# A change to a kernel

A Trainium2 kernel in Tile for eight cores. Each change is traced through the code before it is run; then its result is given, and at the end why.

## The inputs

From the reference program:

~~~python
D_MODEL = 1024
BATCH = 1
SEQ = 512
DEPTH = 1
ATTN_HEADS = 8
ATTN_KV_GROUPS = 2
HEAD_DIM = 64
IDX_HEADS = 4
IDX_DIM = 64
TOPK_MAX = 256
Q_BLOCK = 128
NUM_BUCKETS = 32
MAX_DISTANCE = 128
HGRN_HEADS = 4
HGRN_DIM = 128
HGRN_CHUNK = 64
CONV_W = 512
CONV_K = 3
D_FF = 4 * D_MODEL
ATTN_W = ATTN_HEADS * HEAD_DIM
KV_W = ATTN_KV_GROUPS * HEAD_DIM
HGRN_W = HGRN_HEADS * HGRN_DIM
N_BRANCH = 3
EPS = 1e-6
SPLITS = (ATTN_W, KV_W, KV_W,
          IDX_HEADS * IDX_DIM, IDX_DIM, IDX_HEADS,
          HGRN_W, HGRN_W, HGRN_W, HGRN_W,
          CONV_W, CONV_W, CONV_W,
          N_BRANCH * D_MODEL)
D_IN_PROJ = sum(SPLITS)
kernel_name = "hybrid_dsa_hgrn2_shortconv_block"
_drawn_inputs = setup_float32
def setup_float32(seed: int = 0) -> dict:
    key = jax.random.key(0)
    ks = jax.random.split(key, 16)
    f32 = jnp.float32
    def nrm(k, shape, scale):
        return jax.random.normal(k, shape, f32) * scale
    def gain(k, shape):
        return 1.0 + 0.02 * jax.random.normal(k, shape, f32)
    return {
        'x': nrm(ks[0], (BATCH, SEQ, D_MODEL), 1.0),
        'rel_bias': nrm(ks[1], (NUM_BUCKETS, ATTN_HEADS), 0.5),
        'hgrn_lb': nrm(ks[2], (DEPTH, HGRN_W), 1.0),
        'ln_mix_g': gain(ks[3], (DEPTH, D_MODEL)),
        'w_in': nrm(ks[4], (DEPTH, D_MODEL, D_IN_PROJ), D_MODEL ** -0.5),
        'q_norm_g': gain(ks[5], (DEPTH, HEAD_DIM)),
        'k_norm_g': gain(ks[6], (DEPTH, HEAD_DIM)),
        'hgrn_norm_g': gain(ks[7], (DEPTH, HGRN_DIM)),
        'conv_w': nrm(ks[8], (DEPTH, CONV_K, CONV_W), CONV_K ** -0.5),
        'w_up_attn': nrm(ks[9], (DEPTH, ATTN_W, D_MODEL), ATTN_W ** -0.5),
        'w_up_hgrn': nrm(ks[10], (DEPTH, HGRN_W, D_MODEL), HGRN_W ** -0.5),
        'w_up_conv': nrm(ks[11], (DEPTH, CONV_W, D_MODEL), CONV_W ** -0.5),
        'w_out': nrm(ks[12], (DEPTH, D_MODEL, D_MODEL), D_MODEL ** -0.5),
        'ln_mlp_g': gain(ks[13], (DEPTH, D_MODEL)),
        'w_mlp_up': nrm(ks[14], (DEPTH, D_MODEL, D_FF), D_MODEL ** -0.5),
        'w_mlp_down': nrm(ks[15], (DEPTH, D_FF, D_MODEL), D_FF ** -0.5),
    }
def setup_float32(seed=0):
    import zlib
    import numpy as np
    out = dict(_drawn_inputs(seed))
    spreads = {}
    factors = {'q_norm_g': 8.0, 'k_norm_g': 8.0, 'hgrn_norm_g': 8.0, 'ln_mlp_g': 3.287, 'rel_bias': 5.199}
    for name, (base, spread) in spreads.items():
        noise = np.random.default_rng([zlib.crc32(name.encode()), seed]).standard_normal(out[name].shape)
        drawn = base * np.exp(spread * noise) if base else spread * noise
        out[name] = __import__('jax').numpy.asarray(drawn.astype(out[name].dtype))
    for name, factor in factors.items():
        out[name] = (out[name] * factor).astype(out[name].dtype)
    return out
def setup_inputs():
    return {k: jnp.asarray(v).astype(jnp.bfloat16) for k, v in setup_float32(0).items()}
~~~

## The kernel

This version passes the check below.

~~~python
import math
import numpy as np
import ml_dtypes
import concourse.bass as bass
from concourse import mybir
BF = mybir.dt.bfloat16
F32 = mybir.dt.float32
AF = mybir.ActivationFunctionType
ALU = mybir.AluOpType
AX = mybir.AxisListType
TAGS = {'z1': 'zA', 'z3': 'zA', 'z2': 'zB', 'lk': 'zB', 'oh': 'o2', 'D': 't10', 'hf': 'cj', 'j2': 'cj',
        'ksq': 'g2a', 'qf': 'g2b', 'qsq': 'g2c', 'ikf': 'g2d', 'tm0': 'g2b', 'tm1': 'g2c', 'tm2': 'g2d',
        'kn': 't4a', 'yar': 't4a', 'XK': 't4b', 'aT': 't4b', 'E': 't5', 'wc': 't6a', 'wt': 't6b',
        'x2g': 'bvs', 'yhs': 'hg', 'jo': 'th', 'h2': 's0', 'h2T': 'gt', 'mix': 'wk', 'widx': 't5',  'part0': 'hf32', 'part1': 'g2a', 'part2': 'hf32', 'part3': 'g2a',
        'fr0': 't6a', 'fr1': 't6b', 'fr2': 't5', 'fr3': 'XQ', 'rc0': 'rl0', 'rc1': 'rl1', 'rc2': 'lf', 'rc3': 'o2',
        'wa': 't16', 'wo': 't16', 'MR': 't10', 'yr': 't8c', 'u': 'ccs1', 'hhi': 'pe0', 'hlo': 'pe1', 'hTl': 'pe2', 'kf': 'k2', 'x2': 'k2',
        'rr0': 'zA', 'rr1': 'zB', 'wh': 't8c', 'h2r': 't8c'}
EPS = 1e-6
NEG = -1e30
ALL8 = ("core_a", "core_b", "hbm")
GRP = [list(range(8))]
def input_shard_spec():
    return {
        "x": (None, ALL8, None),
        "w_up_attn": (None, None, ALL8),
        "w_up_hgrn": (None, None, ALL8),
        "w_up_conv": (None, None, ALL8),
        "w_mlp_up": (None, None, ALL8),
        "w_mlp_down": (None, ALL8, None),
        "conv_w": (None, None, ("core_a", "core_b")),
    }
def _bucket(d):
    d = np.maximum(d, 0)
    df = np.maximum(d, 1).astype(np.float32)
    large = 16 + (np.log(df / np.float32(16)) / np.float32(math.log(8.0)) * np.float32(16)).astype(np.int32)
    large = np.minimum(large, 31)
    return np.where(d < 16, d, large)
def _consts():
    bf = ml_dtypes.bfloat16
    c = {}
    c["ident"] = np.eye(128, dtype=bf)
    j = np.arange(1024)
    oh = np.zeros((33, 1024), dtype=np.float32)
    b = _bucket(511 - j)
    for jj in range(512):
        oh[b[jj], jj] = 1.0
    oh[32, 512:] = 1.0
    c["oh"] = oh.astype(bf)
    q = np.arange(64)
    s = np.arange(256)
    cm = np.zeros((8, 128, 256), dtype=np.float32)
    for r in range(8):
        for hf in range(2):
            t = 64 * r + q
            cm[r, hf * 64:(hf + 1) * 64] = np.where((hf * 256 + s)[None, :] <= t[:, None], 0.0, NEG)
    core = np.zeros((8, 128, 264), dtype=np.float32)
    core[:, :, 0:256] = cm
    core[0::2, :, 256] = NEG
    c["core"] = core.astype(bf)
    rep = np.zeros((128, 2, 128), dtype=np.float32)
    for hf in range(2):
        for i in range(2):
            rep[hf * 64 + q, hf, i * 64 + q] = NEG
    rv = np.zeros((128, 128), dtype=np.float32)
    for i in range(2):
        rv[i * 64 + 63 - q, i * 64 + q] = 1.0
    m = np.zeros((128, 8, 128), dtype=np.float32)
    i = np.arange(128)
    for l in range(7):
        B = 128 >> l
        same = (i[:, None] // B) == (i[None, :] // B)
        m[:, l, :] = same & ((i[:, None] % B) < B // 2) & ((i[None, :] % B) >= B // 2)
    m[:, 7, :] = np.eye(128)
    pm = np.zeros((128, 2, 128), dtype=np.float32)
    for hf in range(2):
        for h2 in range(2):
            pm[hf * 64 + q, 0, h2 * 64 + q] = 1.0
    pm[q, 1, 64 + q] = 1.0
    pf = pm[:, 0, :].copy()
    sel = np.zeros((128, 4, 64), dtype=np.float32)
    for R in range(8):
        for t in range(4):
            for jj in range(16):
                sel[R * 16 + jj, t, 16 * t + jj] = 1.0
    c["cb"] = np.concatenate([pm.reshape(128, 256), rep.reshape(128, 256), rv, sel.reshape(128, 256), m.reshape(128, 1024)], axis=1).astype(bf)
    eye = np.eye(128, dtype=np.float32)
    c["cf"] = np.concatenate([pf, eye, eye[::-1], np.roll(eye, 64, axis=1)], axis=1)
    return c
def kernel(tc, ins, outs):
    nc = tc.nc
    pid = nc.partition_id()
    grp = pid // 2
    half = pid % 2
    C = {k: nc.inline_tensor(v, name="c_" + k) for k, v in _consts().items()}
    sb = tc.sbuf_pool(name="sb", bufs=1)
    pp = tc.psum_pool(name="pp", bufs=1)
    dr = tc.tile_pool(name="dr", bufs=1, space=bass.MemoryType.DRAM)
    V, A, P, T, S = nc.vector, nc.scalar, nc.gpsimd, nc.tensor, nc.sync
    RP = nc.gpsimd
    with sb as pool, pp as psum, dr as dpool, tc.manual_schedule():
        def t(shape, dt, name):
            return pool.tile(shape, dt, name=name, tag=TAGS.get(name, name))
        turn = list(range(8))
        def ps(shape=(128, 512), dt=F32, b=None):
            if b is None:
                b = turn.pop(0)
                turn.append(b)
            return psum.tile(list(shape), dt, name="ps", tag="bank%d" % b)
        def mm(out, lhsT, rhs, start=True, stop=True):
            T.matmul(out, lhsT=lhsT, rhs=rhs, start=start, stop=stop)
        def act(out, in_, func=AF.Copy, **kw):
            A.activation(out=out, in_=in_, func=func, **kw)
        def stt(out, in0, scalar, in1, op0, op1, eng=None):
            (eng or V).scalar_tensor_tensor(out=out, in0=in0, scalar=scalar, in1=in1, op0=op0, op1=op1)
        def tt(out, a, b, op, eng=None):
            (eng or V).tensor_tensor(out=out, in0=a, in1=b, op=op)
        def ts(out, a, s1, op0, eng=None, s2=None, op1=None):
            if op1 is None:
                (eng or V).tensor_scalar(out=out, in0=a, scalar1=s1, scalar2=None, op0=op0)
            else:
                (eng or V).tensor_scalar(out=out, in0=a, scalar1=s1, scalar2=s2, op0=op0, op1=op1)
        class Exchange:
            def __init__(self, stream, outs_):
                self.cm = tc.collective(replica_groups=GRP, shared_outs=outs_, sems=len(outs_), stream=stream)
                self.cc = self.cm.__enter__()
                self.free = list(self.cc.sems)
            def send(self, dst, src, **kw):
                recv = self.free.pop(0)
                inc = self.cc.remote_dma_broadcast_einops(dst, src, remote_sem=recv, **kw)
                self.cc.wait_inc(recv, inc, acquire=[dst])
            def close(self):
                self.cm.__exit__(None, None, None)
        W = ins["w_in"][0].rearrange("(a p) d -> p a d", p=128)
        X = ins["x"][0]
        ident = t([128, 128], BF, "ident")
        xc = t([128, 512], BF, "xc")
        g1 = t([128, 512], BF, "g1")
        g2 = t([128, 512], BF, "g2")
        cf = t([128, 4, 128], F32, "cf")
        pairf, identf, antif, swapf = (cf[:, n] for n in range(4))
        widx = t([128, 8, 324], BF, "widx")
        wa = t([128, 8, 768], BF, "wa")
        wh = t([128, 8, 4, 128], BF, "wh")
        rows = t([16, 128], BF, "rows")
        V.memset(rows[:], 0.0)
        dm = t([128, 512], BF, "dm")
        V.memset(dm[:], 0.0)
        def warm(n, b):
            p = ps(b=b)
            for _ in range(n):
                mm(p[:], dm[:, 0:128], dm[:])
        negh = t([128, 16], F32, "negh")
        V.memset(negh[:], -0.5)
        tiny = t([128, 16], F32, "tiny")
        act(tiny[:], negh[:], AF.Square)
        cfv = C["cf"][:].rearrange("p (a b) -> p a b", a=4)
        for ch in range(2):
            (S, P)[ch].dma_start(out=xc[ch * 64:(ch + 1) * 64, :], in_=X[:, ch * 512:(ch + 1) * 512])
        for ch in range(2):
            (S, P)[ch].dma_start(out=g1[ch * 64:(ch + 1) * 64, :], in_=ins["ln_mix_g"][0, ch * 512:(ch + 1) * 512].partition_broadcast(64))
        A.dma_start(out=cf[:, 0:1], in_=cfv[:, 0:1])
        A.dma_start(out=widx[:], in_=W[:, :, 768:1092])
        S.dma_start(out=ident[:], in_=C["ident"][:])
        def load_wh(n):
            S.dma_start(out=wh[:, :, n, :], in_=W[:, :, bass.ds(grp * 128 + (1092 + 512 * n), 128)])
        load_wh(1)
        oh = t([33, 1024], BF, "oh")
        rbx = t([33, 8], BF, "rbx")
        core = t([128, 264], BF, "core")
        V.memset(rbx[32:33, :], NEG)
        S.dma_start(out=oh[:], in_=C["oh"][:])
        S.dma_start(out=rbx[0:32, :], in_=ins["rel_bias"][:, :])
        S.dma_start(out=core[:], in_=C["core"][bass.ds(pid, 1)].rearrange("a p f -> (a p) f"))
        cmask = core[:, 0:256]
        S.dma_start(out=rows[8:11, :], in_=ins["conv_w"][0])
        S.dma_start(out=rows[13:14, :], in_=ins["hgrn_norm_g"][:, :])
        for n, nm in ((11, "q_norm_g"), (12, "k_norm_g")):
            S.dma_start(out=rows[n:n + 1, :].rearrange("a (b c) -> a b c", b=2), in_=ins[nm][:, :].unsqueeze(1).to_broadcast([1, 2, 64]))
        hrp = t([128, 9, 8, 64], BF, "hrp")
        P.memset(hrp[:, 0], 0.0)
        ika = t([128, 8, 2, 64], BF, "ika")
        kvr = t([128, 8, 4, 64], BF, "kvr")
        first = Exchange("in", [hrp[:, 1:9], ika[:], kvr[:]])
        onesf = t([128, 256], F32, "onesf")
        P.memset(onesf[:], 1.0)
        selm = t([128, 256], BF, "selm")
        qbd = t([128, 4, 128], BF, "qbd")
        P.memset(qbd[:], 0.0)
        def rpow(dst, src, n, parts=128, inv=1.0, eng=V):
            eng.tensor_scalar(out=dst, in0=src, scalar1=inv, scalar2=EPS, op0=ALU.mult, op1=ALU.add)
            tt(dst, dst, negh[0:parts, 0:n], ALU.pow, RP)
        def hx(k):
            return (k % 4) * 2 + k // 4
        ss1 = t([128, 1], F32, "ss1")
        r1 = t([128, 1], F32, "r1")
        j1 = t([128, 512], BF, "j2")
        act(j1[:], xc[:], AF.Square, accum_out=ss1[:])
        pss1 = ps((128, 1))
        mm(pss1[:], pairf, ss1[:])
        warm(4, 7)
        rpow(r1[:], pss1[:], 1, inv=1.0 / 1024)
        hf = t([128, 512], F32, "hf32")
        hhi = t([128, 512], BF, "hhi")
        hlo = t([128, 512], BF, "hlo")
        for ch in range(2):
            c = slice(ch * 256, (ch + 1) * 256)
            stt(hhi[:, c], xc[:, c], r1[:], g1[:, c], ALU.mult, ALU.mult)
        stt(hf[:], xc[:], r1[:], g1[:], ALU.mult, ALU.mult)
        tt(hlo[:], hf[:], hhi[:], ALU.subtract)
        hTo = t([128, 8, 64], BF, "hTo")
        hTl = t([128, 8, 64], BF, "hTl")
        for n, (src, dst) in enumerate(((hhi, hTo), (hlo, hTl))):
            for ch in range(2):
                p = ps((128, 2, 128), BF, b=(1, 2, 7, 6)[2 * n + ch])
                for j in range(2):
                    T.transpose(p[:, j], src[:, (2 * ch + j) * 128:(2 * ch + j + 1) * 128], ident[:])
                act(dst[:, ch * 4:(ch + 1) * 4].rearrange("p (a b) c -> p a (b c)", b=2), p[:])
            if n == 0:
                piw = ps((128, 4), b=5)
                for k in range(8):
                    for i in range(2):
                        mm(piw[i * 64:(i + 1) * 64, :], hTo[:, hx(k), :], widx[:, k, 320:324], k == 0, False)
        first.send(hrp[:, 1:9], hTo[:], repeat="R p b f -> S p R b f")
        turn[:] = [3, 4, 6, 7, 0, 1, 2, 5]
        pik = ps((128, 64))
        for n in range(16):
            k, src = n // 2, (hTo, hTl)[n % 2]
            for i in range(2):
                mm(pik[i * 64:(i + 1) * 64, :], widx[:, k, 256:320], src[:, hx(k), :], n == 0, n == 15)
        ik2 = t([128, 2, 64], BF, "ik2")
        act(ik2[:, 0], pik[:])
        tt(ik2[:, 1], pik[:], ik2[:, 0], ALU.subtract)
        first.send(ika[:], ik2[:], repeat="R p b f -> S p R b f")
        P.memset(wa[0:1, 0, 512:513], 0.0)
        piq = ps((128, 2, 64))
        for j in range(2):
            for n in range(16):
                k, src = n // 2, (hTo, hTl)[n % 2]
                mm(piq[:, j], widx[:, k, j * 128:(j + 1) * 128], src[:, hx(k), :], n == 0, n == 15)
        for k in range(8):
            for i in range(2):
                mm(piw[i * 64:(i + 1) * 64, :], hTl[:, hx(k), :], widx[:, k, 320:324], False, k == 7)
        iw = t([128, 4], F32, "iw")
        iqh = t([128, 2, 64], BF, "iqh")
        iql = t([128, 2, 64], BF, "iql")
        act(iqh[:], piq[:])
        tt(iql[:], piq[:], iqh[:], ALU.subtract)
        act(iw[:], piw[:])
        S.dma_start(out=wa[:, :, 512:768], in_=W[:, :, 512:768])
        S.dma_start(out=cf[:, 1:4], in_=cfv[:, 1:4])
        S.dma_start(out=wa[:, :, 0:512], in_=W[:, :, 0:512])
        load_wh(0)
        load_wh(2)
        sc = [ps((128, 2, 256)) for _ in range(2)]
        terms = ((iqh, 0), (iql, 0), (iqh, 1))
        for j in range(2):
            for n, (qq, hl) in enumerate(terms):
                for hf_ in range(2):
                    for i in range(2):
                        r = slice(i * 64, (i + 1) * 64)
                        mm(sc[i][hf_ * 64:(hf_ + 1) * 64, j, :], qq[r, j, :], ika[r, hf_ * 4:(hf_ + 1) * 4, hl, :], n == 0, n == 2)
        rl = [t([128, 2, 256], F32, "rl%d" % i) for i in range(2)]
        s0 = t([128, 256], F32, "s0")
        s0b = t([128, 256], F32, "s0b")
        prev = cmask
        for n in range(4):
            j, i = n // 2, n % 2
            act(rl[i][:, j], sc[i][:, j], AF.Relu)
            dst = (s0, s0b)[n % 2]
            for c in (slice(0, 128), slice(128, 256)):
                stt(dst[:, c], rl[i][:, j, c], iw[:, n:n + 1], prev[:, c], ALU.mult, ALU.add)
            prev = dst[:]
        top = t([128, 128], F32, "top")
        wk = t([128, 256], F32, "wk")
        def topk():
            cur = s0b
            for r in range(16):
                V.max(out=top[:, r * 8:(r + 1) * 8], in_=cur[:])
                yield
                if r < 15:
                    V.match_replace(out=wk[:], in_to_replace=top[:, r * 8:(r + 1) * 8], in_values=cur[:], imm_value=-3.0e38)
                    cur = wk
                    yield
        rounds = topk()
        def step(n=1):
            for _ in range(n):
                next(rounds, None)
        turn[:] = [0, 1, 2, 3, 4, 5, 6, 7]
        pz = ps((128, 2, 256))
        for k in range(8):
            mm(pz[:, 0], wh[:, k, 1], hrp[:, 1:5, hx(k), :], k == 0, k == 7)
        cols = t([128, 16], F32, "cols")
        pr2 = ps((128, 16), BF)
        T.transpose(pr2[:], rows[:], ident[0:16, 0:16])
        act(cols[:, 8:16], pr2[:, 8:16])
        gqk = t([128, 1], F32, "gqk")
        stt(gqk[:], cols[:, 11:12], 0.125, cols[:, 12:13], ALU.mult, ALU.mult)
        ghh = t([128, 1], F32, "ghh")
        P.tensor_scalar(out=ghh[:], in0=cols[:, 13:14], scalar1=0.5, scalar2=None, op0=ALU.mult)
        bvs = t([8, 1024], BF, "bvs")
        for c2 in range(2):
            pb = ps((8, 512))
            mm(pb[:], rbx[:], oh[:, c2 * 512:(c2 + 1) * 512])
            act(bvs[:, c2 * 512:(c2 + 1) * 512], pb[:])
        bvd = dpool.tile([8, 1024], BF, name="bvd")
        A.dma_start(out=bvd[:], in_=bvs[:])
        pkv = ps((128, 256))
        for k in range(8):
            for i in range(2):
                mm(pkv[i * 64:(i + 1) * 64, :], hTo[:, hx(k), :], wa[:, k, 512:768], k == 0, k == 7)
        kvo = t([128, 4, 64], BF, "kvo")
        kf = t([64, 2, 64], F32, "kf")
        kss = t([64, 2], F32, "kss")
        junk = t([128, 64], F32, "junk")
        for g in range(2):
            act(junk[0:64], pkv[0:64, g * 64:(g + 1) * 64], AF.Square, accum_out=kss[:, g:g + 1])
        act(kf[:].rearrange("p a b -> p (a b)"), pkv[0:64, 0:128])
        act(kvo[:, 2:4].rearrange("p a b -> p (a b)"), pkv[:, 128:256])
        rpow(kss[:], kss[:], 2, 64, inv=1.0 / 64, eng=P)
        kn = t([64, 2, 2, 64], F32, "kn")
        tt(kn[:], kf[:].unsqueeze(2).to_broadcast([64, 2, 2, 64]), kss[:].unsqueeze(2).unsqueeze(3).to_broadcast([64, 2, 2, 64]), ALU.mult, P)
        for k in range(8):
            mm(pz[:, 1], wh[:, k, 1], hrp[:, bass.ds(half * 4 + 1, 4), hx(k), :], k == 0, k == 7)
        pq = ps((128, 256))
        pqh = ps((128, 256))
        pk = ps((128, 2, 64))
        z1 = t([128, 512], F32, "z1")
        z2 = t([128, 512], F32, "z2")
        z3 = t([128, 512], F32, "z3")
        lf = t([128, 512], F32, "lf")
        tz = t([128, 512], F32, "tz")
        kk = t([128, 512], BF, "kk")
        pzf = pz[:].rearrange("p a b -> p (a b)")
        act(z1[:], pzf, AF.Abs)
        act(z2[:], z1[:], AF.Exp, scale=-1.0)
        act(tz[:], pzf, AF.Tanh, scale=0.5)
        for g in range(2):
            T.transpose(pk[:, g], kn[:, g].rearrange("p a b -> p (a b)"), identf[0:64, 0:64])
        act(kvo[:, 0:2], pk[:], scale=gqk[:])
        act(z3[:], z2[:], AF.Ln, bias=1.0)
        act(tiny[:], negh[:], AF.Exp)
        act(kk[:], tz[:], scale=-0.5, bias=0.5)
        for k in range(8):
            for i in range(2):
                mm(pq[i * 64:(i + 1) * 64, :], hTo[:, hx(k), :], wa[:, k, i * 256:(i + 1) * 256], k == 0, k == 7)
        for k in range(8):
            mm(pqh[:], wh[:, k, 0], hrp[:, bass.ds(half * 4 + 1, 4), hx(k), :], k == 0, k == 7)
        step(11)
        stt(lf[:], pzf, 0.0, z3[:], ALU.min, ALU.subtract)
        step()
        G = t([128, 512], F32, "G")
        V.tensor_tensor_scan(out=G[:, 256:512], data0=onesf[:], data1=lf[:, 256:512], initial=0.0, op0=ALU.mult, op1=ALU.add)
        step()
        first.send(kvr[:], kvo[:], repeat="R p b f -> S p R b f")
        P.memset(wh[0:1, 0, 3, 0:1], 0.0)
        load_wh(3)
        wc = t([128, 8, 3, 128], BF, "wc")
        for n in (1, 2, 0):
            S.dma_start(out=wc[:, :, n, :], in_=W[:, :, bass.ds(grp * 128 + (3140 + 512 * n), 128)])
        cb = t([128, 1920], BF, "cb")
        S.dma_start(out=cb[:], in_=C["cb"][:])
        pairm = cb[:, 0:256].rearrange("p (a b) -> p a b", a=2)
        rep = cb[:, 256:512].rearrange("p (a b) -> p a b", a=2)
        rev = cb[:, 512:640]
        sel = cb[:, 640:896].rearrange("p (a b) -> p a b", a=4)
        lmask = cb[:, 896:1920].rearrange("p (a b) -> p a b", a=8)
        wt = t([128, 8, 3, 128], BF, "wt")
        def load_wt(n):
            S.dma_start(out=wt[:, :, n, :], in_=W[:, :, bass.ds(pid * 128 + (4676 + 1024 * n), 128)])
        load_wt(1)
        bias = t([128, 4, 512], BF, "bias")
        for i in range(2):
            base = bvd[:, bass.ds(448 - pid * 64, 64)]
            src = bass.AP(base.tensor, base.offset + i * 1024, [[1, 64], [2048, 4], [1, 512]])
            S.dma_start(out=bias[i * 64:(i + 1) * 64], in_=src)
        load_wt(2)
        load_wt(0)
        wu = t([128, 3, 4, 128], BF, "wu")
        for n, nm in ((1, "w_up_hgrn"), (2, "w_up_conv"), (0, "w_up_attn")):
            S.dma_start(out=wu[:, n], in_=ins[nm][0].rearrange("(a p) d -> p a d", p=128))
        for ch in range(2):
            S.dma_start(out=g2[ch * 64:(ch + 1) * 64, :], in_=ins["ln_mlp_g"][0, ch * 512:(ch + 1) * 512].partition_broadcast(64))
        wo = t([128, 8, 1024], BF, "wo")
        wov = ins["w_out"][0].rearrange("(a p) d -> p a d", p=128)
        first.close()
        ident2 = t([128, 128], BF, "ident2")
        P.tensor_scalar(out=ident2[:], in0=ident[:], scalar1=2.0, scalar2=None, op0=ALU.mult)
        wdg = t([128, 3, 128], BF, "wdg")
        for n in range(3):
            P.tensor_scalar(out=wdg[:, n], in0=ident[:], scalar1=cols[:, 8 + n:9 + n], scalar2=None, op0=ALU.mult)
        flagf = t([128, 1], F32, "flagf")
        P.tensor_copy(out=flagf[:], in_=core[:, 256:257])
        qf = t([128, 256], F32, "qf")
        qss = t([128, 4], F32, "qss")
        for g in range(4):
            act(junk[:], pq[:, g * 64:(g + 1) * 64], AF.Square, accum_out=qss[:, g:g + 1])
        act(qf[:], pq[:])
        qh = t([128, 256], BF, "qh")
        act(qh[:], pqh[:])
        D = t([128, 10, 256], F32, "D")
        E = t([128, 10, 256], BF, "E")
        XK = t([128, 8, 256], BF, "XK")
        XQ = t([128, 9, 256], BF, "XQ")
        Gw = G[:, 256:512]
        kkb = kk[:, 256:512].unsqueeze(1)
        qhb = qh[:].unsqueeze(1)
        def decay(l, eng):
            B = 256 >> l
            gv = Gw.rearrange("p (n b) -> p n b", b=B)
            dv = D[:, l].rearrange("p (n b) -> p n b", b=B)
            h = B // 2
            gm = gv[:, :, h - 1:h].to_broadcast([128, 256 // B, h])
            tt(dv[:, :, 0:h], gm, gv[:, :, 0:h], ALU.subtract, eng)
            if eng is V:
                step()
            tt(dv[:, :, h:B], gv[:, :, h:B], gm, ALU.subtract, eng)
            if eng is V:
                step()
        act(E[:, 8], Gw, AF.Exp)
        decay(4, P)
        decay(5, P)
        decay(6, P)
        gneg = t([128, 1], F32, "gneg")
        P.tensor_scalar(out=gneg[:], in0=Gw[:, 127:128], scalar1=-1.0, scalar2=None, op0=ALU.mult)
        decay(7, V)
        rpow(qss[:], qss[:], 4, 128, inv=1.0 / 64, eng=P)
        qn = t([128, 4, 64], BF, "qn")
        tt(qn[:], qf[:].rearrange("p (h d) -> p h d", h=4), qss[:].unsqueeze(2).to_broadcast([128, 4, 64]), ALU.mult, P)
        act(E[:, 4:8], D[:, 4:8], AF.Exp)
        act(E[:, 0, 0:128], Gw[:, 0:128], AF.Exp, scale=-1.0, bias=Gw[:, 127:128])
        act(E[:, 0, 128:256], Gw[:, 128:256], AF.Exp, bias=gneg[:])
        pi = ps((128, 2, 256))
        for n in range(2):
            src = hrp[:, 1:5] if n == 0 else hrp[:, bass.ds(half * 4 + 1, 4)]
            for k in range(8):
                mm(pi[:, n], wh[:, k, 2], src[:, :, hx(k), :], k == 0, k == 7)
        iT = t([128, 512], BF, "iT")
        act(iT[:], pi[:].rearrange("p a b -> p (a b)"))
        pgh = ps((128, 256))
        for k in range(8):
            mm(pgh[:], wh[:, k, 3], hrp[:, bass.ds(half * 4 + 1, 4), hx(k), :], k == 0, k == 7)
        ihv = t([128, 4, 128], BF, "ihv")
        ih, iv = ihv[:, 0:2], ihv[:, 2:4]
        for l in (1, 2, 3):
            decay(l, V)
        tt(XK[:, 4:8], E[:, 4:8], kkb.to_broadcast([128, 4, 256]), ALU.mult, P)
        tt(XQ[:, 4:9], E[:, 4:9], qhb.to_broadcast([128, 5, 256]), ALU.mult)
        step()
        V.tensor_tensor_scan(out=G[:, 0:256], data0=onesf[:], data1=lf[:, 0:256], initial=0.0, op0=ALU.mult, op1=ALU.add)
        step()
        step()
        gend = t([128, 1], F32, "gend")
        tt(gend[:], G[:, 255:256], flagf[:], ALU.add, P)
        act(E[:, 1:4], D[:, 1:4], AF.Exp)
        hg = t([128, 256], F32, "hg")
        act(hg[:], pgh[:])
        th = t([128, 256], F32, "th")
        act(th[:], hg[:], AF.Tanh, scale=0.5)
        kd = t([128, 256], BF, "kd")
        vb = t([128, 4, 128], BF, "vb")
        yr = t([128, 2, 8, 256], BF, "yr")
        yar = t([128, 8, 4, 64], BF, "yar")
        mixr = t([128, 8, 64], BF, "mixr")
        mid = Exchange("mid", [yr[:, 1], yr[:, 0], yar[:], mixr[:]])
        pcs = []
        for n in (1, 2):
            p = ps((128, 258), b=2 + n)
            for k in range(8):
                mm(p[:, 0:2], wc[:, k, n], hrp[:, bass.ds(half * 4, 1), hx(k), 62:64].rearrange("p a b -> p (a b)"), k == 0, k == 7)
            for k in range(8):
                mm(p[:, 2:258], wc[:, k, n], hrp[:, bass.ds(half * 4 + 1, 4), hx(k), :], k == 0, k == 7)
            c = t([128, 258], F32, "ccs%d" % n)
            act(c[:], p[:])
            pcs.append(c)
        pqt = ps((128, 2, 2, 64), BF, b=2)
        for n in range(2):
            T.transpose(pqt[:, n].rearrange("p a b -> p (a b)"), qn[:, 2 * n:2 * n + 2, :].rearrange("p a b -> p (a b)"), ident[:])
        for i in range(2):
            r = slice(i * 64, (i + 1) * 64)
            act(qbd[r, :, r].rearrange("p (h n) c -> p n h c", h=2), pqt[r])
        piv = ps((128, 4, 128), BF, b=7)
        for w in range(4):
            T.transpose(piv[:, w], iT[:, w * 128:(w + 1) * 128], ident[:])
        act(ihv[:], piv[:])
        act(E[:, 9], G[:, 0:256], AF.Exp, scale=-1.0, bias=gend[:])
        tt(kd[:], kk[:, 0:256], E[:, 9], ALU.mult, P)
        pcb = ps((128, 256), b=6)
        for k in range(8):
            mm(pcb[:], wc[:, k, 0], hrp[:, bass.ds(half * 4 + 1, 4), hx(k), :], k == 0, k == 7)
        cbs = t([128, 256], F32, "cbs")
        act(cbs[:], pcb[:])
        pLs = [ps(b=n) for n in range(4)]
        for j in range(4):
            mm(pLs[j][:], qbd[:, j], kvr[:, :, j // 2, :], True, False)
        MP = t([128, 2, 8, 128], BF, "MP")
        MR = t([128, 4, 4, 128], BF, "MR")
        hb = t([128, 2, 256], BF, "hb")
        lb = t([128, 128], BF, "lb")
        def levels(w, h4):
            c = slice(w * 128, (w + 1) * 128)
            p = ps((128, 4, 128), b=(5, 7)[w])
            for l4 in range(4):
                l = h4 * 4 + l4
                if l < 7:
                    mm(p[:, l4], XK[:, l + 1, c], XQ[:, l + 1, c])
                else:
                    mm(p[:, l4], kk[:, 256 + w * 128:384 + w * 128], qh[:, c])
            act(MR[:, w * 2 + h4], p[:])
            tt(MP[:, w, h4 * 4:(h4 + 1) * 4], MR[:, w * 2 + h4], lmask[:, h4 * 4:(h4 + 1) * 4], ALU.mult, P)
        ub = t([128, 258], BF, "ub")
        tt(ub[:], pcs[0][:], pcs[1][:], ALU.mult, P)
        for w in range(2):
            levels(w, 1)
        sg = t([128, 256], F32, "sg")
        tt(XK[:, 0:4], E[:, 0:4], kkb.to_broadcast([128, 4, 256]), ALU.mult)
        step()
        tt(XQ[:, 0:4], E[:, 0:4], qhb.to_broadcast([128, 4, 256]), ALU.mult)
        step()
        S.dma_start(out=wo[:, 0:4], in_=wov[:, 0:4])
        tau = t([128, 3, 512], F32, "tau")
        pg, ready = {}, []
        todo = [(b, k) for b in (1, 2, 0) for k in range(8)]
        gate_bank = {1: 6, 2: 5, 0: 6}
        def gates(n):
            for b, k in todo[:n]:
                if k == 0:
                    pg[b] = ps(b=gate_bank[b])
                mm(pg[b][:], wt[:, k, b], hrp[:, 1:9, hx(k), :], k == 0, k == 7)
                if k == 7:
                    ready.append(b)
            del todo[:n]
        def flush():
            for b in ready:
                act(tau[:, b], pg[b][:], AF.Tanh, scale=0.5)
            ready.clear()
        gates(4)
        for w in range(2):
            levels(w, 0)
        gates(4)
        flush()
        stt(sg[:], th[:], 1.0, hg[:], ALU.add, ALU.mult)
        step()
        step(40)
        yhc = t([128, 2, 256], BF, "yhc")
        pm = ps((128, 512), b=4)
        T.transpose(pm[:, 0:128], top[:], swapf)
        tsw = t([128, 128], F32, "tsw")
        V.tensor_copy(out=tsw[:], in_=pm[:, 0:128])
        pst = ps((128, 384), b=5)
        mm(pst[:, 0:128], XK[:, 0, 0:128], XQ[:, 0, 128:256])
        for n in range(3):
            mm(pst[:, 128:384], wdg[:, n], ub[:, n:n + 256], n == 0, n == 2)
        T.transpose(pm[:, 128:256], tsw[:], antif)
        php = ps((128, 2, 256), b=7)
        for a in range(2):
            mm(php[:, a], kd[:, a * 128:(a + 1) * 128], XQ[:, 8, :])
        act(lb[:], pst[:, 0:128])
        act(hb[:], php[:])
        for j in range(4):
            mm(pLs[j][:], rev, bias[:, j], False, False)
        jk = t([128, 128], F32, "jk")
        thr = t([128, 1], F32, "thr")
        tt(jk[:], pm[:, 128:256], top[:], ALU.max)
        V.tensor_reduce(out=thr[:], in_=jk[:], axis=AX.X, op=ALU.min)
        lt = t([128, 256], BF, "ltb")
        eq = t([128, 256], BF, "eq")
        cntb = t([128, 1], BF, "cntb")
        cnt = t([128, 2], F32, "cnt")
        jke = t([128, 128], F32, "jke")
        V.tensor_scalar(out=eq[:], in0=s0b[:], scalar1=thr[:], scalar2=None, op0=ALU.is_equal, op1=ALU.add, accum_out=cnt[:, 0:1])
        act(lt[:], s0b[:], AF.Sign, scale=-1.0, bias=thr[:])
        act(lt[:], lt[:], scale=-1.5, bias=0.5)
        V.tensor_copy(out=cntb[:], in_=cnt[:, 0:1])
        mm(pm[:, 256:257], pairm[:, 1, :], cntb[:])
        V.tensor_scalar(out=jke[:], in0=jk[:], scalar1=thr[:], scalar2=None, op0=ALU.is_equal, op1=ALU.add, accum_out=cnt[:, 1:2])
        tr = t([128, 256], BF, "tr")
        V.tensor_tensor_scan(out=tr[:], data0=onesf[:], data1=eq[:], initial=0.0, op0=ALU.mult, op1=ALU.add)
        nd = t([128, 1], F32, "nd")
        act(nd[:], pm[:, 256:257], AF.Relu, scale=-1.0, bias=cnt[:, 1:2])
        for rr in range(2):
            r = slice(rr * 64, (rr + 1) * 64)
            act(vb[r], kvr[r, rr::2, 2:4, :].rearrange("p a b c -> p a (b c)"))
        stt(selm[:], tr[:], nd[:], lt[:], ALU.is_gt, ALU.is_gt)
        tt(yhc[:, 1], cbs[:], pst[:, 128:384], ALU.mult)
        mid.send(yr[:, 1], yhc[:, 1], repeat="R p f -> S p R f")
        oss = t([128, 2], F32, "oss")
        yh = t([128, 2, 128], BF, "yh")
        jo = t([128, 2, 128], F32, "jo")
        pov = ps((128, 2, 128), b=7)
        for w in range(2):
            lst = [(MP[:, w, l], iv[:, w]) for l in range(8)]
            lst += [(hb[:, a, w * 128:(w + 1) * 128], ih[:, a]) for a in range(2)]
            if w == 1:
                lst.append((lb[:], iv[:, 0]))
            for n, (l_, r_) in enumerate(lst):
                mm(pov[:, w], l_, r_, n == 0, n == len(lst) - 1)
        for w in range(2):
            act(jo[:, w], pov[:, w], AF.Square, accum_out=oss[:, w:w + 1])
        ovs = t([128, 2, 128], F32, "ovs")
        act(ovs[:], pov[:])
        rpow(oss[:], oss[:], 2, inv=1.0 / 128, eng=P)
        for w in range(2):
            ts(yh[:, w], ovs[:, w], oss[:, w:w + 1], ALU.mult, P)
        yat = t([128, 4, 64], BF, "yat")
        dgs, pes, sms, pbs = {}, {}, {}, {}
        def smax(j):
            pL = pLs[j]
            mx = pool.tile([128, 1], F32, name="mx%d" % j)
            V.tensor_reduce(out=mx[:], in_=pL[:], axis=AX.X, op=ALU.max, negate=True)
            pes[j] = t([128, 512], BF, "pe%d" % j)
            sms[j] = pool.tile([128, 1], F32, name="sm%d" % j)
            act(pes[j][:], pL[:], AF.Exp, bias=mx[:], accum_out=sms[j][:])
            dgs[j] = t([128, 128], BF, "dgs%d" % j)
        def norm(j):
            V.reciprocal(out=sms[j][:], in_=sms[j][:])
            ts(dgs[j][:], ident[:], sms[j][:], ALU.mult)
        def probs(j, evac):
            pT = ps((128, 4, 128), b=j)
            for c in range(4):
                mm(pT[:, c], pes[j][:, c * 128:(c + 1) * 128], dgs[j][:])
            pbs[j] = t([128, 4, 128], BF, "pb%d" % j)
            evac(pbs[j][:], pT[:])
        def copy(o, i):
            V.tensor_copy(out=o, in_=i)
        def values(j):
            g = j // 2
            for c in range(4):
                for i in range(2):
                    mm(pyT[i * 64:(i + 1) * 64, j, :], vb[:, c, g * 64:(g + 1) * 64], pbs[j][:, c, i * 64:(i + 1) * 64], c == 0, c == 3)
        for j in range(4):
            for hf_ in range(2):
                mm(pLs[j][:, hf_ * 256:(hf_ + 1) * 256], rep[:, hf_], selm[:], False, hf_ == 1)
        smax(0)
        smax(1)
        gates(8)
        pyt = ps((128, 256), BF, b=4)
        for w in range(2):
            T.transpose(pyt[:, w * 128:(w + 1) * 128], yh[:, w], ident[:])
        smax(2)
        smax(3)
        norm(0)
        norm(1)
        norm(2)
        norm(3)
        stt(yhc[:, 0], pyt[:], ghh[:], sg[:], ALU.mult, ALU.mult)
        mid.send(yr[:, 0], yhc[:, 0], repeat="R p f -> S p R f")
        pyT = ps((128, 4, 64), b=7)
        probs(0, act)
        probs(1, act)
        gates(2)
        probs(2, copy)
        probs(3, act)
        for j in range(4):
            values(j)
        act(yat[:], pyT[:])
        mid.send(yar[:], yat[:], repeat="R p b f -> S p R b f")
        P.memset(wo[0:1, 4, 0:1], 0.0)
        S.dma_start(out=wo[:, 4:8], in_=wov[:, 4:8])
        tm = [t([128, 512], F32, "tm%d" % b) for b in range(3)]
        gates(len(todo) - 8)
        flush()
        for b in (2, 1):
            p = ps(b=b)
            for k in range(4):
                mm(p[:], wu[:, b, k], yr[:, b - 1, 2 * k:2 * k + 2, :], k == 0, k == 3)
            stt(tm[b][:], tau[:, b], 1.0, p[:], ALU.add, ALU.mult)
        gates(24)
        flush()
        tt(tm[1][:], tm[1][:], tm[2][:], ALU.add)
        mix = t([128, 512], BF, "mix")
        for hf_ in range(2):
            r = slice(hf_ * 256, (hf_ + 1) * 256)
            p = ps((128, 256), b=(3, 0)[hf_])
            for k in range(4):
                mm(p[:], wu[:, 0, k], yar[:, hf_ * 4:(hf_ + 1) * 4, k, :], k == 0, k == 3)
            stt(tm[0][:, r], tau[:, 0, r], 1.0, p[:], ALU.add, ALU.mult)
            tt(mix[:, r], tm[0][:, r], tm[1][:, r], ALU.add, (P, V)[hf_])
        mid.send(mixr[:], mix[:], rearrange="R p (S t) -> S p R t")
        wmu = t([128, 8, 512], BF, "wmu")
        P.memset(wmu[0:1, 0, 0:1], 0.0)
        S.dma_start(out=wmu[:], in_=ins["w_mlp_up"][0].rearrange("(a p) d -> p a d", p=128))
        mid.close()
        h2r = t([128, 4, 8, 2, 64], BF, "h2r")
        rcs = [t([128, 4, 256], BF, "rc%d" % c) for c in range(4)]
        frs = [t([64, 8, 256], BF, "fr%d" % c) for c in range(4)]
        rcl = rcs[:3] + [rcs[3][:, 0:2], rcs[3][:, 2:4]]
        frl = frs[:3] + [frs[3][0:32], frs[3][32:64]]
        fin = Exchange("fin", [h2r[:, j] for j in range(4)] + [r[:] for r in rcl] + [f[:] for f in frl])
        px = ps(b=2)
        mm(px[:], ident2[:], xc[:], True, False)
        warm(9, 1)
        for k in range(8):
            for ch in range(2):
                mm(px[ch * 64:(ch + 1) * 64, :], mixr[:, k, :], wo[:, k, ch * 512:(ch + 1) * 512], False, k == 7)
        x2 = t([128, 512], F32, "x2")
        h2 = t([128, 512], BF, "h2")
        j2 = t([128, 512], BF, "j2")
        ss2 = t([128, 1], F32, "ss2")
        for c in (slice(0, 128), slice(128, 256), slice(256, 512)):
            stt(h2[:, c], px[:, c], 0.5, g2[:, c], ALU.mult, ALU.mult)
        h2T = t([128, 4, 2, 64], BF, "h2T")
        for j in range(4):
            ph2 = ps((128, 128), BF, b=(3, 4, 5, 6)[j])
            T.transpose(ph2[:], h2[:, j * 128:(j + 1) * 128], ident[:])
            dst = h2T[:, j].rearrange("p b c -> p (b c)")
            if j % 2 == 0:
                act(dst, ph2[:])
            else:
                V.tensor_copy(out=dst, in_=ph2[:])
            fin.send(h2r[:, j], h2T[:, j], repeat="R p b f -> S p R b f")
        wmd = t([128, 4, 1024], BF, "wmd")
        P.memset(wmd[0:1, 0, 0:1], 0.0)
        S.dma_start(out=wmd[:], in_=ins["w_mlp_down"][0].rearrange("(a p) d -> p a d", p=128))
        act(j2[:], px[:], AF.Square, scale=0.5, accum_out=ss2[:])
        act(x2[:], px[:], scale=0.5)
        warm(7, 1)
        r2 = t([128, 1], F32, "r2")
        aT = t([128, 4, 512], BF, "aT")
        pf = [ps(b=(0, 7, 3, 4)[f]) for f in range(4)]
        pss = ps((128, 1), b=5)
        for js in ((0,), (1,), (2, 3)):
            for f in range(4):
                for j in js:
                    for h_ in range(2):
                        mm(pf[f][:], wmu[:, h_ * 4 + j, f * 128:(f + 1) * 128], h2r[:, j, :, h_, :], j == 0 and h_ == 0, j == 3 and h_ == 1)
            if js == (0,):
                mm(pss[:], pairf, ss2[:])
                ts(r2[:], pss[:], 1.0 / 1024, ALU.mult, None, EPS, ALU.add)
                V.reciprocal(out=r2[:], in_=r2[:])
        for f in range(4):
            rr = t([128, 512], F32, "rr%d" % (f % 2))
            ts(rr[:], pf[f][:], 0.0, ALU.max)
            act(aT[:, f].rearrange("p (u s j) -> p s u j", u=4, s=8), rr[:].rearrange("p (s u j) -> p s u j", u=4, s=8), AF.Square)
        ov = outs[0][0].rearrange("(r t) c -> t r c", t=64)
        turn[:] = [1, 2, 5, 6, 0, 7, 3, 4]
        parts = {}
        fos = [t([128, 256], BF, "fo%d" % c) for c in range(2)]
        def down(c, us):
            pd = {u4: ps((128, 256)) for u4 in us}
            if c not in parts:
                parts[c] = t([128, 4, 256], BF, "part%d" % c)
            for f in range(4):
                for u4 in us:
                    mm(pd[u4][:], aT[:, f, u4 * 128:(u4 + 1) * 128], wmd[:, f, c * 256:(c + 1) * 256], f == 0, f == 3)
            for u4 in us:
                if u4 % 2 == 0:
                    act(parts[c][:, u4], pd[u4][:])
                else:
                    V.tensor_copy(out=parts[c][:, u4], in_=pd[u4][:])
        def reduce(c, us=slice(0, 4)):
            fin.send(rcs[c][:, us], parts[c][:, us], rearrange="R (S j) a c -> S (R j) a c")
        def total(c, us=range(4)):
            a, b = us[0] * 16, us[-1] * 16 + 16
            base = (c // 2) * 64
            r = slice(base + a, base + b)
            p = ps((128, 256))
            for u4 in us:
                mm(p[base:base + 64, :], sel[:, u4, :], rcs[c][:, u4, :], u4 == us[0], u4 == us[-1])
            fo = fos[c % 2][r, :]
            stt(fo, p[r, :], r2[r, :], x2[r, (c % 2) * 256:(c % 2 + 1) * 256], ALU.mult, ALU.add)
            fr = frs[c][a:b]
            fin.send(fr, fo, repeat="R p f -> S p R f")
            S.dma_start(out=ov[a:b, :, c * 256:(c + 1) * 256], in_=fr)
        down(0, range(4))
        reduce(0)
        down(1, range(2))
        down(1, range(2, 4))
        reduce(1)
        down(2, range(2))
        total(0)
        down(2, range(2, 4))
        reduce(2)
        total(1)
        down(3, range(2))
        reduce(3, slice(0, 2))
        down(3, range(2, 4))
        reduce(3, slice(2, 4))
        total(2)
        total(3, range(2))
        total(3, range(2, 4))
        fin.close()
~~~

## The check

Each version is built for the chip and then run in the instruction-level simulator with its race detector on. The run must end, and the outputs must be finite and agree with the reference within bounds. A version can fail by a data race, a semaphore race, a deadlock, NaN or inf, wrong values, a read of memory that it has not written, or a refusal by the build. The simulator fills memory that was never written with NaN and refuses most reads of bytes that still belong to an earlier tile. Tile gives a tile its slot at its first write; tiles of one tag take their slots in the order in which the code first writes them, while other ready work may be reordered; a deadlock over slots is found when the kernel is built.

## Change 1, to the kernel above

~~~diff
--- before.py
+++ after.py
@@ -83,8 +83,7 @@
             for jj in range(16):
                 sel[R * 16 + jj, t, 16 * t + jj] = 1.0
     c["cb"] = np.concatenate([pm.reshape(128, 256), rep.reshape(128, 256), rv, sel.reshape(128, 256), m.reshape(128, 1024)], axis=1).astype(bf)
-    eye = np.eye(128, dtype=np.float32)
-    c["cf"] = np.concatenate([pf, eye, eye[::-1], np.roll(eye, 64, axis=1)], axis=1)
+    c["cf"] = pf
     return c
 def kernel(tc, ins, outs):
     nc = tc.nc
@@ -153,12 +152,11 @@
         V.memset(negh[:], -0.5)
         tiny = t([128, 16], F32, "tiny")
         act(tiny[:], negh[:], AF.Square)
-        cfv = C["cf"][:].rearrange("p (a b) -> p a b", a=4)
         for ch in range(2):
             (S, P)[ch].dma_start(out=xc[ch * 64:(ch + 1) * 64, :], in_=X[:, ch * 512:(ch + 1) * 512])
         for ch in range(2):
             (S, P)[ch].dma_start(out=g1[ch * 64:(ch + 1) * 64, :], in_=ins["ln_mix_g"][0, ch * 512:(ch + 1) * 512].partition_broadcast(64))
-        A.dma_start(out=cf[:, 0:1], in_=cfv[:, 0:1])
+        A.dma_start(out=cf[:, 0:1], in_=C["cf"][:].unsqueeze(1))
         A.dma_start(out=widx[:], in_=W[:, :, 768:1092])
         S.dma_start(out=ident[:], in_=C["ident"][:])
         def load_wh(n):
@@ -183,6 +181,10 @@
         first = Exchange("in", [hrp[:, 1:9], ika[:], kvr[:]])
         onesf = t([128, 256], F32, "onesf")
         P.memset(onesf[:], 1.0)
+        P.tensor_copy(out=identf, in_=ident[:])
+        for i in range(2):
+            P.tensor_copy(out=swapf[:, i * 64:(i + 1) * 64], in_=ident[:, (1 - i) * 64:(2 - i) * 64])
+        P.tensor_copy(out=antif, in_=ident[:, ::-1])
         selm = t([128, 256], BF, "selm")
         qbd = t([128, 4, 128], BF, "qbd")
         P.memset(qbd[:], 0.0)
@@ -247,9 +249,8 @@
         tt(iql[:], piq[:], iqh[:], ALU.subtract)
         act(iw[:], piw[:])
         S.dma_start(out=wa[:, :, 512:768], in_=W[:, :, 512:768])
-        S.dma_start(out=cf[:, 1:4], in_=cfv[:, 1:4])
+        load_wh(0)
         S.dma_start(out=wa[:, :, 0:512], in_=W[:, :, 0:512])
-        load_wh(0)
         load_wh(2)
         sc = [ps((128, 2, 256)) for _ in range(2)]
         terms = ((iqh, 0), (iql, 0), (iqh, 1))
@@ -324,6 +325,8 @@
         pq = ps((128, 256))
         pqh = ps((128, 256))
         pk = ps((128, 2, 64))
+        for k in range(8):
+            mm(pqh[:], wh[:, k, 0], hrp[:, bass.ds(half * 4 + 1, 4), hx(k), :], k == 0, k == 7)
         z1 = t([128, 512], F32, "z1")
         z2 = t([128, 512], F32, "z2")
         z3 = t([128, 512], F32, "z3")
@@ -343,8 +346,6 @@
         for k in range(8):
             for i in range(2):
                 mm(pq[i * 64:(i + 1) * 64, :], hTo[:, hx(k), :], wa[:, k, i * 256:(i + 1) * 256], k == 0, k == 7)
-        for k in range(8):
-            mm(pqh[:], wh[:, k, 0], hrp[:, bass.ds(half * 4 + 1, 4), hx(k), :], k == 0, k == 7)
         step(11)
         stt(lf[:], pzf, 0.0, z3[:], ALU.min, ALU.subtract)
         step()
@@ -358,7 +359,6 @@
         for n in (1, 2, 0):
             S.dma_start(out=wc[:, :, n, :], in_=W[:, :, bass.ds(grp * 128 + (3140 + 512 * n), 128)])
         cb = t([128, 1920], BF, "cb")
-        S.dma_start(out=cb[:], in_=C["cb"][:])
         pairm = cb[:, 0:256].rearrange("p (a b) -> p a b", a=2)
         rep = cb[:, 256:512].rearrange("p (a b) -> p a b", a=2)
         rev = cb[:, 512:640]
@@ -368,6 +368,7 @@
         def load_wt(n):
             S.dma_start(out=wt[:, :, n, :], in_=W[:, :, bass.ds(pid * 128 + (4676 + 1024 * n), 128)])
         load_wt(1)
+        S.dma_start(out=cb[:], in_=C["cb"][:])
         bias = t([128, 4, 512], BF, "bias")
         for i in range(2):
             base = bvd[:, bass.ds(448 - pid * 64, 64)]
@@ -429,14 +430,14 @@
         act(E[:, 4:8], D[:, 4:8], AF.Exp)
         act(E[:, 0, 0:128], Gw[:, 0:128], AF.Exp, scale=-1.0, bias=Gw[:, 127:128])
         act(E[:, 0, 128:256], Gw[:, 128:256], AF.Exp, bias=gneg[:])
-        pi = ps((128, 2, 256))
+        pi = ps((128, 2, 256), b=1)
         for n in range(2):
             src = hrp[:, 1:5] if n == 0 else hrp[:, bass.ds(half * 4 + 1, 4)]
             for k in range(8):
                 mm(pi[:, n], wh[:, k, 2], src[:, :, hx(k), :], k == 0, k == 7)
         iT = t([128, 512], BF, "iT")
         act(iT[:], pi[:].rearrange("p a b -> p (a b)"))
-        pgh = ps((128, 256))
+        pgh = ps((128, 256), b=2)
         for k in range(8):
             mm(pgh[:], wh[:, k, 3], hrp[:, bass.ds(half * 4 + 1, 4), hx(k), :], k == 0, k == 7)
         ihv = t([128, 4, 128], BF, "ihv")
@@ -509,18 +510,11 @@
             tt(MP[:, w, h4 * 4:(h4 + 1) * 4], MR[:, w * 2 + h4], lmask[:, h4 * 4:(h4 + 1) * 4], ALU.mult, P)
         ub = t([128, 258], BF, "ub")
         tt(ub[:], pcs[0][:], pcs[1][:], ALU.mult, P)
-        for w in range(2):
-            levels(w, 1)
-        sg = t([128, 256], F32, "sg")
-        tt(XK[:, 0:4], E[:, 0:4], kkb.to_broadcast([128, 4, 256]), ALU.mult)
-        step()
-        tt(XQ[:, 0:4], E[:, 0:4], qhb.to_broadcast([128, 4, 256]), ALU.mult)
-        step()
         S.dma_start(out=wo[:, 0:4], in_=wov[:, 0:4])
         tau = t([128, 3, 512], F32, "tau")
         pg, ready = {}, []
         todo = [(b, k) for b in (1, 2, 0) for k in range(8)]
-        gate_bank = {1: 6, 2: 5, 0: 6}
+        gate_bank = {1: 6, 2: 6, 0: 5}
         def gates(n):
             for b, k in todo[:n]:
                 if k == 0:
@@ -533,11 +527,19 @@
             for b in ready:
                 act(tau[:, b], pg[b][:], AF.Tanh, scale=0.5)
             ready.clear()
+        for w in range(2):
+            levels(w, 1)
         gates(4)
+        sg = t([128, 256], F32, "sg")
+        tt(XK[:, 0:4], E[:, 0:4], kkb.to_broadcast([128, 4, 256]), ALU.mult)
+        step()
+        tt(XQ[:, 0:4], E[:, 0:4], qhb.to_broadcast([128, 4, 256]), ALU.mult)
+        step()
+        gates(4)
+        flush()
         for w in range(2):
             levels(w, 0)
-        gates(4)
-        flush()
+        gates(6)
         stt(sg[:], th[:], 1.0, hg[:], ALU.add, ALU.mult)
         step()
         step(40)
~~~

### Trace

1. Hunks in order.
 - `c["cf"]` shrinks from [128,512] to `pf`, [128,128] float32. `cfv` goes, and the DMA into `cf[:, 0:1]` reads `C["cf"][:].unsqueeze(1)`.
 - Four `P.tensor_copy` calls' worth of writes (one, a loop of two, one) fill `identf`, `swapf`, `antif` from `ident`. The DMA into `cf[:, 1:4]` goes.
 - `load_wh(0)` moves ahead of the `wa[:, :, 0:512]` load on S.
 - The `pqh` matmuls move ahead of the `pk` transposes and `pq`.
 - The `cb` load moves behind `load_wt(1)`.
 - `pi` gets b=1 and `pgh` b=2 instead of taking the next turn.
 - `levels(w, 1)`, the `XK`/`XQ` products and `sg` move below the `gates` definitions. The `wo[:, 0:4]` load comes earlier.
 - `gate_bank` becomes {1: 6, 2: 6, 0: 5}, and the gate calls become 4, 4, flush, levels, 6.

2. Do the constants keep their values? `np.roll(eye, 64, axis=1)` has column c equal to eye's column c-64 mod 128. For i=0, `swapf[:, 0:64]` takes `ident[:, 64:128]`. For i=1, `swapf[:, 64:128]` takes `ident[:, 0:64]`. These agree. `eye[::-1]` has row p with its one at column 127-p, and `ident[:, ::-1]` puts it at the same place. `identf` is the plain copy. 0 and 1 are exact in bf16, so the float32 results are equal.

3. Are these copies legal? Source and destination are in SBUF, so the GpSimd bar on PSUM does not apply. The partition dim is 0..127 with step one row. The reversed slice yields step -1 in the free dimension. The Trainium skill, on VectorE performance modes, treats step -1 as an ordinary access step; it gives no separate GpSimd rule. Whether the slicing accepts `[:, ::-1]` is builder behaviour that no printed line settles. It remains a small open risk of refusal. The `unsqueeze(1)` shape [128,1,128] matches `cf[:, 0:1]`.

4. Who writes `cf` before its reads? `pairf` is read by `mm(pss1[:], pairf, ss1[:])` after the A DMA. `identf[0:64, 0:64]` is first read at the `pk` transposes, `swapf` and `antif` at the `top` transposes. All follow the copies in code, and the copies follow `S.dma_start(out=ident[:], ...)`. Tile therefore has a writer for each region and makes the semaphores. P waits for `ident`, a DMA on S that waits for nothing on P. No cycle. The copies touch only each core's own partitions, so no Q7 core reads what another wrote.

5. `load_wh(0)`: it writes `wh[:, :, 0, :]`, disjoint from slices 1, 2, 3. S reaches it after `wa[:, :, 512:768]`, which waits for the P memset of `wa[0:1, 0, 512:513]` behind the `ika` send. That send needs `ik2`, made before. The moved `pqh` matmuls read `wh[:, k, 0]`, whose load stands earlier in the code, and `hrp` slots that `pz` has already read.

6. Banks there. After `turn[:] = [0..7]`: `pz` 0, `pr2` 1, `pb` 2 and 3, `pkv` 4, `pq` 5, `pqh` 6, `pk` 7. Bank 6's previous tile is `sc[0]`, read out by `act(rl[i]...)` earlier. First-write order per tag is unchanged, because `pqh`, `pk`, `pq` carry different tags. Could T stall with `kn` behind it? `kn` comes from P and A work on `pkv`, issued earlier on T. No cycle.

7. `cb`: its views are made before the load, but the first read is `lmask` in `levels`, far below. `pairm`, `rep`, `rev`, `sel` are later still. `load_wt(1)` writes tag `t6b`, whose only other tile, `fr1`, comes at the end. The order of two S loads changes, nothing else.

8. `pi` on bank 1: previous tile `pr2`, evacuated by `act(cols[:, 8:16], ...)`. `pgh` on bank 2: previous tile the first `pb`, evacuated into `bvs`. Next on bank 2 is `pqt`, which must now wait for `act(hg[:], pgh[:])`. On A that stands after `act(E[:, 1:4], ...)`, which needs the V decays, which need `G` and the `topk` steps. None needs a T instruction after `pgh`, so the wait ends. `pLs[0]` follows `pz` on bank 0, released by `stt(lf[:], pzf, ...)`; `pLs[1]` follows `pi`, released by `act(iT...)`; `pLs[2]` follows `pqt`, released by the `qbd` copies. Is a later turn-based `ps()` shifted? From here to `turn[:] = [1, 2, 5, ...]` every `ps` names b. Closed.

9. Gate counts, with `todo` = b1 k0..7, b2 k0..7, b0 k0..7.
 - First `gates(4)`: bank 6 after `pcb` (read by `act(cbs...)`), b1 k0..3.
 - Second: k4..7, ready=[1]; `flush` writes `tau[:, 1]`.
 - `gates(6)`: `pg[2]` on bank 6, waiting for that tanh on A; k0..5.
 - `gates(8)`: b2 k6, k7, ready=[2]; `pg[0]` on bank 5, k0..5.
 - `gates(2)`: b0 k6, k7, ready=[2, 0]; `todo` empty, 24 of 24.
 - `gates(len(todo) - 8)` is `gates(-8)`: an empty slice, and the `del` removes nothing. In the earlier form len was 6 and the call `gates(-2)` took four, so a negative count is defined here.
 - The following `flush` writes `tau[:, 2]` and `tau[:, 0]`, before the first `stt(tm[b]...)`. `gates(24)` does nothing.

10. Can the two open gates meet other tiles? Bank 6 after `pg[2]` is next used by `ph2`, j=3, past the flush. Bank 5 runs `levels(0,1)`, `levels(0,0)`, `pst`, `pg[0]`, then `ph2` and `pss`. `pg[0]` opens after `pst`, whose readers are `act(lb...)` and `tt(yhc[:, 1], cbs, pst...)`, both issued earlier. The Trainium skill, on PSUM, says a first matmul clears bits over its whole bank. No other group runs in bank 6 or 5 while these are open: `pyt` uses 4, `pyT` 7, `probs` banks 0..3.

11. `levels(w, 1)` reads `XK`/`XQ` 5..7 and `kk`, `qh`, written earlier. `levels(w, 0)` reads 1..4, and the V products of 0..3 precede it. A runs MR, MR, tau, MR, MR; T supplies them in that order, while of these `gates(6)` waits only for the tau. V's step order is unchanged, and `step(40)` drains the rounds before `top` is transposed.

12. The `wo[:, 0:4]` load shares tag `t16` with `wa`; the last `wa` reads are the `pq` matmuls, issued well before. Tile waits for them. S holds no later load that `levels` or the gates need: `wt` 1, 2, 0 all precede it. `wt` slices 2 and 0 are read earlier than before, but their loads are issued above on S and depend only on `bvd`.

13. Weighing: values, banks and waits all close. The riskiest new access is `pg[2]` reusing bank 6, closed by the `flush()` between the second `gates(4)` and `gates(6)`. What stays open is the reversed slice of `ident`, whose acceptance is not shown. A pass is the forecast.

Verdict before the run: it passes the check (chance of passing: 86 in 100).

### Result

The version passed the check.

## Why change 1 passed

A near version deadlocked:

~~~text
concourse.bass_interp.DeadlockException: Deadlock detected!
Tile ps_748 (needed by I-749, InstMatmult from kernel.py::109) is waiting for a slot of tag 'bank5' of pool 'pp' (bufs=1); all of that tag's slots are held by ps_729.
If the tiles on a line above must be live at the same time, raise bufs= for their tag or give some of them another tag.
Core 0, ins I-750, InstMatmult from kernel.py::109 deadlocked waiting for instruction I-749, InstMatmult from kernel.py::109 to start in instruction I-750
Core 0, ins I-751, InstMatmult from kernel.py::109 deadlocked waiting for instruction I-749, InstMatmult from kernel.py::109 to start in instruction I-751
[cut]
~~~

From that version to this one:

~~~diff
--- before.py
+++ after.py
@@ -515,5 +515,5 @@
         pg, ready = {}, []
         todo = [(b, k) for b in (1, 2, 0) for k in range(8)]
-        gate_bank = {1: 6, 2: 5, 0: 6}
+        gate_bank = {1: 6, 2: 6, 0: 5}
         def gates(n):
             for b, k in todo[:n]:
@@ -537,8 +537,8 @@
         step()
         gates(4)
+        flush()
         for w in range(2):
             levels(w, 0)
         gates(6)
-        flush()
         stt(sg[:], th[:], 1.0, hg[:], ALU.add, ALU.mult)
         step()
~~~

The easiest place to break was the gate accumulator left open across `pst`. `gates(6)` opens `pg[2]` and issues only k0..5; k6 and k7 follow in `gates(8)`, after `smax(1)`. Between them, T must issue `pst`, on bank 5.

`gate_bank = {1: 6, 2: 6, 0: 5}` keeps `pg[2]` on bank 6. Bank 5 goes to `pg[0]`, opened in `gates(8)` after `pst` and its readers `act(lb...)` and the `yhc[:, 1]` product.

The near version had `2: 5`. Its message says `ps_748`, needed by matmul I-749, waits for a `bank5` slot held by `ps_729`. The message gives no source names, but the code leaves one pair: of the near version's bank-5 tiles only `pg[2]` still lacks matmuls of its own when T reaches the next one, `pst`, so `ps_729` is `pg[2]` and `ps_748` is `pst`. `pg[2]` is released only after its tanh, which needs k7; k7 stands behind `pst` in T's order. I-750 and I-751 queue behind I-749. The deciding rule, one slot per bank tag (`bufs=1`), is in the message and in `psum_pool(name="pp", bufs=1)`; T's fixed program order comes from the code.

Since `pg[2]` now follows `pg[1]` on bank 6, the moved `flush()` places the `tau[:, 1]` tanh before `gates(6)`. The new bank with the old flush position was not run.

The trace in hindsight. Steps 9 and 10 decide it. Step 9 splits b2 into k0..5 and k6..7; step 10 puts bank 5 in the order `levels(0,1)`, `levels(0,0)`, `pst`, `pg[0]`. Recounted, 4+4+6+8+2 is 24, and `gates(-8)` on the empty list takes none.

No step's conclusion is false, but the words "depend only on `bvd`" in step 12 are too narrow: ahead of those loads S also waits at `load_wh(3)` for the P memset behind the `kvr` send, in both versions. Step 13 names the `flush()` as what closes the risk on bank 6; the near run shows the bank-5 entry of `gate_bank` mattered, which step 10 had covered without calling it the main risk.

Step 3 left the reversed slice `ident[:, ::-1]` on builder behaviour; the pass settles that the build accepts it and that the simulator gives good values. A chip run is not shown.

To carry over. When a matmul accumulation is split so that its last matmuls are issued later, list every tile of the same single-slot PSUM bank first written between its first and last matmul on that queue. Check too that the previous tile's last read is issued before the bank is reopened.
